# A change to a kernel

A Trainium2 kernel in Tile for eight cores. Each change is traced through the code before it is run; then its result is given, and at the end why.

## The inputs

From the reference program:

~~~python
D_MODEL = 1024
BATCH = 1
SEQ = 512
DEPTH = 2
D_FF = 4 * D_MODEL
EPS = 1e-6
NEG_BIG = -1e30
M_HEADS = 4
M_DIM = D_MODEL // 16
M_WIDTH = M_HEADS * M_DIM
M_CONV = 4
M_CHUNK = 128
A_HEADS = 4
A_DIM = D_MODEL // 16
A_WIDTH = A_HEADS * 2 * A_DIM
ROT_DIM = A_DIM // 4
ROPE_THETA = 500000.0
Q_BLOCK = 128
H_HEADS = 4
H_DK = D_MODEL // 16
H_DV = D_MODEL // 16
H_WIDTH = H_HEADS * H_DV
H_CHUNK = 64
D_MIX = M_WIDTH + A_WIDTH + H_WIDTH
M_COLS = 4 * M_WIDTH + 2 * M_HEADS
A_COLS = 3 * A_WIDTH
H_COLS = 4 * H_WIDTH
D_IN = M_COLS + A_COLS + H_COLS
kernel_name = 'hymba_style_mlstm_diffattn_hgrn2'
_drawn_inputs = setup_float32
def setup_float32(seed: int = 0) -> dict:
    key = jax.random.key(0)
    ks = jax.random.split(key, 20)
    f32 = jnp.float32
    nrm = lambda k, shp, s: jax.random.normal(k, shp, f32) * s
    f_bias = jnp.broadcast_to(jnp.linspace(3.0, 6.0, M_HEADS, dtype=f32), (DEPTH, M_HEADS))
    mlstm_gate_b = jnp.stack([nrm(ks[4], (DEPTH, M_HEADS), 0.1), f_bias + nrm(ks[5], (DEPTH, M_HEADS), 0.1)], axis=1)
    return {
        'x': jax.random.normal(ks[0], (BATCH, SEQ, D_MODEL), f32),
        'norm1_g': 1.0 + nrm(ks[1], (DEPTH, D_MODEL), 0.02),
        'w_in': nrm(ks[2], (DEPTH, D_MODEL, D_IN), D_MODEL ** -0.5),
        'mlstm_conv_w': nrm(ks[3], (DEPTH, M_CONV, 2 * M_WIDTH), M_CONV ** -0.5),
        'mlstm_gate_b': mlstm_gate_b,
        'mlstm_norm_g': 1.0 + nrm(ks[6], (DEPTH, M_DIM), 0.02),
        'diff_q_norm_g': 1.0 + nrm(ks[7], (DEPTH, A_DIM), 0.02),
        'diff_k_norm_g': 1.0 + nrm(ks[8], (DEPTH, A_DIM), 0.02),
        'diff_lambda': nrm(ks[9], (DEPTH, 4, A_DIM), 0.1),
        'diff_subln_g': 1.0 + nrm(ks[10], (DEPTH, 2 * A_DIM), 0.02),
        'hgrn_lb_param': nrm(ks[11], (DEPTH, H_HEADS * H_DK), 1.0),
        'hgrn_norm_g': 1.0 + nrm(ks[12], (DEPTH, H_DV), 0.02),
        'w_out': nrm(ks[13], (DEPTH, D_MIX, D_MODEL), D_MIX ** -0.5),
        'norm2_g': 1.0 + nrm(ks[14], (DEPTH, D_MODEL), 0.02),
        'w_up': nrm(ks[15], (DEPTH, D_MODEL, D_FF), D_MODEL ** -0.5),
        'w_down': nrm(ks[16], (DEPTH, D_FF, D_MODEL), D_FF ** -0.5),
    }
def setup_float32(seed=0):
    import zlib
    import numpy as np
    out = dict(_drawn_inputs(seed))
    spreads = {}
    factors = {'mlstm_norm_g': 8.0,
     'diff_q_norm_g': 4.968,
     'diff_k_norm_g': 4.705,
     'diff_subln_g': 4.471,
     'hgrn_lb_param': 3.101,
     'hgrn_norm_g': 8.0}
    for name, (base, spread) in spreads.items():
        noise = np.random.default_rng([zlib.crc32(name.encode()), seed]).standard_normal(out[name].shape)
        drawn = base * np.exp(spread * noise) if base else spread * noise
        out[name] = __import__('jax').numpy.asarray(drawn.astype(out[name].dtype))
    for name, factor in factors.items():
        out[name] = (out[name] * factor).astype(out[name].dtype)
    return out
def setup_inputs():
    return {k: jnp.asarray(v).astype(jnp.bfloat16) for k, v in setup_float32(0).items()}
~~~

## The kernel

This version passes the check below. Parts that the changes do not touch are left out, as marked.

~~~python
import math
import ml_dtypes
import numpy as np
import concourse.bass as bass
import concourse.tile as tile
from concourse import mybir
AF = mybir.ActivationFunctionType
ALU = mybir.AluOpType
AX = mybir.AxisListType
BF = mybir.dt.bfloat16
F32 = mybir.dt.float32
G8 = [list(range(8))]
T = 512
EPS = 1e-6
DBG = None
LEVELS = [64, 32, 16, 8, 4, 2, 1]
def input_shard_spec():
    c8 = ("core_a", "core_b", "hbm")
    return {
        "w_out": (None, None, c8),
        "w_up": (None, None, c8),
        "w_down": (None, c8, None),
    }
def _consts():
# ... lines 25 to 51 left out
    for m in LEVELS:
        bt = t // (2 * m)
        piv = bt * 2 * m + m - 1
        lv[m] = np.where(t > piv, (u > piv) & (u <= t), (u > t) & (u <= piv)).astype(np.float32)
        masks.append(((u // (2 * m)) == bt) & (t > piv) & (u <= piv))
    masks.append(u == t)
    small = np.stack([m.astype(np.float32) for m in masks[2:]])
    small = small.reshape(6, 4, 32, 4, 32)[:, range(4), :, range(4), :]
    small = small.transpose(0, 2, 1, 3).reshape(128, 6 * 32)
    bm = np.repeat(np.kron(np.eye(4), np.ones((32, 1))), 32, axis=1)
    suf = (u > t).astype(np.float32)
    inc = (u <= t).astype(np.float32)
    c["B"] = np.concatenate(
        [lv[64], lv[32], lv[16], lv[8], lv[4], lv[2], lv[1], suf, lv[4], lv[2], lv[1], inc]
        + [small, small, bm]
        + [np.where(u > t, 1e30, 0.0).astype(np.float32)],
        axis=1,
    ).astype(bf)
    c["F"] = np.concatenate([np.eye(128), inc], axis=1).astype(np.float32)
    return c
def kernel(tc, ins, outs):
    nc = tc.nc
    C = _consts()
    pid = nc.partition_id()
    h4 = pid % 4
    def dump(name, ap):
        if DBG is not None:
            shp = list(ap.shape)
            d = nc.dram_tensor("dbg_" + name, shp, ap.dtype)
            DBG.append(("dbg_" + name, shp))
            nc.sync.dma_start(out=d[:] if len(shp) == 2 else d[:, :, :], in_=ap)
    with tc.tile_pool(name="sb", bufs=1) as sb, tc.tile_pool(name="wk", bufs=2) as wk, tc.tile_pool(
        name="ps", bufs=8, space=bass.MemoryType.PSUM
    ) as ps, tc.manual_schedule(engines={mybir.EngineType.PE, mybir.EngineType.SP}):
        nc.scalar.preload_act_table_set("natural_log_exp_and_others")
        def pt(name):
            return ps.tile([128, 512], F32, name=name, tag="b")
        def ptb(name):
            return ps.tile([128, 1024], BF, name=name, tag="b")
        V, S, PE, POOL = nc.vector, nc.scalar, nc.tensor, nc.gpsimd
        x_ap = ins["x"]
        xin = sb.tile([128, 4, 1024], BF, name="xin", tag="part")
        xo = sb.tile([128, 4, 128], BF, name="xo")
        cid = sb.tile([128, 128], BF, name="cid")
        spg = sb.tile([8, 128], BF, name="spg")
        spo = sb.tile([4, 128], BF, name="spo")
        nc.sync.dma_start(out=cid[:], in_=nc.inline_tensor(C["ident"], name="c_ident")[:, :])
        nc.sync.dma_start(out=spg[0:8, :], in_=ins["norm1_g"][0].rearrange("(k p) -> k p", p=128))
        for b in range(4):
            nc.sync.dma_start(out=xin[:, b, :], in_=x_ap[0, b * 128 : (b + 1) * 128, :])
        sp = sb.tile([16, 128], BF, name="sp")
        nc.vector.memset(sp[:], 0.0)
        rowp = sb.tile([1, 768], BF, name="rowp")
        nc.gpsimd.memset(rowp[:], 0.0)
        win = [sb.tile([128, 8, 514], BF, name=f"win{l}") for l in range(2)]
        wo = [sb.tile([128, 8, 128], BF, name=f"wo{l}") for l in range(2)]
        wu = [sb.tile([128, 8, 512], BF, name=f"wu{l}") for l in range(2)]
        wd = [sb.tile([128, 4, 1024], BF, name=f"wd{l}") for l in range(2)]
        cA = sb.tile([128, 384], BF, name="cA")
        cB = sb.tile([128, 17 * 128], BF, name="cB")
        cT = cB[:, 0:2048].bitcast(F32)
        trif = sb.tile([128, 128], F32, name="trif")
        cT_d = nc.inline_tensor(C["T"], name="c_T")
        cA_d = nc.inline_tensor(C["A"], name="c_A")
        cB_d = nc.inline_tensor(C["B"], name="c_B")
        cF_d = nc.inline_tensor(C["F"], name="c_F")
        def load_win(l):
            w = ins["w_in"][l].rearrange("(k p) c -> p k c", p=128)
            def piece(dst, base, stride, n):
                nc.sync.dma_start(out=win[l][:, :, dst : dst + n], in_=w[:, :, bass.ds(h4 * stride + base, n)])
            return piece
        def load_win_a(l):
            piece = load_win(l)
            for j in (1, 0, 2):
                piece(128 * j, 1032 + 512 * j, 128, 128)
        def load_win_b(l):
            piece = load_win(l)
            for dst, base in (
                (0, 0), (64, 256), (128, 2568), (192, 2824), (256, 768), (320, 3336), (386, 512), (450, 3080),
            ):
                piece(dst, base, 64, 64)
            piece(384, 1024, 1, 1)
            piece(385, 1028, 1, 1)
        def load_rest(l):
            woap = ins["w_out"][l]
            nc.sync.dma_start(out=wo[l][:, 0:4, :], in_=woap[256:768, :].rearrange("(s p) c -> p s c", p=128))
            nc.sync.dma_start(out=wo[l][0:64, 4:8, :], in_=woap[0:256, :].rearrange("(s p) c -> p s c", p=64))
            nc.sync.dma_start(out=wo[l][64:128, 4:8, :], in_=woap[768:1024, :].rearrange("(s p) c -> p s c", p=64))
            nc.sync.dma_start(out=wu[l][:], in_=ins["w_up"][l].rearrange("(k p) c -> p k c", p=128))
            nc.sync.dma_start(out=wd[l][:], in_=ins["w_down"][l].rearrange("(k p) c -> p k c", p=128))
        with tc.If(pid < 4) as cmp:
            POOL.memset(win[1][:, :, 384:514], 0.0)
            load_win_a(0)
            nc.sync.dma_start(out=cA[:], in_=cA_d[:, :])
# ... lines 146 to 153 left out
        with cmp.Else():
            load_win_b(0)
            nc.sync.dma_start(out=trif[:], in_=cF_d[:, 128:256])
            nc.sync.dma_start(out=cB[:], in_=cB_d[:, :])
            nc.gpsimd.dma_start(
                out=rowp[:, 384:388],
                in_=ins["mlstm_gate_b"].rearrange("(o l) a h -> o (l a) h", o=1)[:, :, bass.ds(h4, 1)],
            )
            for hf in range(2):
                nc.gpsimd.dma_start(
                    out=sp[0:8, hf * 64 : hf * 64 + 64],
                    in_=ins["mlstm_conv_w"].rearrange("l j c -> (l j) c")[:, bass.ds(h4 * 64 + hf * 256, 64)],
                )
                nc.gpsimd.dma_start(
                    out=sp[8:10, hf * 64 : hf * 64 + 64], in_=ins["hgrn_lb_param"][:, bass.ds(h4 * 64, 64)]
                )
            nc.gpsimd.dma_start(out=rowp[:, 0:128], in_=ins["mlstm_norm_g"].rearrange("(o l) d -> o (l d)", o=1))
            nc.gpsimd.dma_start(out=rowp[:, 128:256], in_=ins["hgrn_norm_g"].rearrange("(o l) d -> o (l d)", o=1))
            for l in range(2):
                nc.gpsimd.dma_start(
                    out=rowp[:, 256 + 64 * l : 320 + 64 * l],
                    in_=ins["hgrn_lb_param"][l : l + 1, bass.ds(h4 * 64, 64)],
                )
        nc.sync.dma_start(out=spo[0:2, :], in_=ins["norm2_g"][:, bass.ds(pid * 128, 128)])
        nc.sync.dma_start(out=spo[2:4, :], in_=ins["norm1_g"][:, bass.ds(pid * 128, 128)])
        nc.sync.dma_start(
            out=xo[:], in_=x_ap[0, :, bass.ds(pid * 128, 128)].rearrange("(b p) c -> p b c", p=128)
        )
        load_rest(0)
        ones = sb.tile([128, 128], BF, name="ones")
        V.memset(ones[:], 1.0)
        onesf = sb.tile([128, 128], F32, name="onesf")
        V.memset(onesf[:], 1.0)
        epst = sb.tile([128, 1], F32, name="epst")
        V.memset(epst[:], EPS)
        nrow = sb.tile([1, 512], F32, name="nrow")
        POOL.memset(nrow[:], -1e30)
        scol = sb.tile([128, 1], F32, name="scol")
        V.memset(scol[0:64, :], 1.0)
        V.memset(scol[64:128, :], 0.125)
        zr = sb.tile([128, 4], F32, name="zr")
        V.memset(zr[:], 0.0)
        p = ptb("spgt")
        PE.transpose(p[:, 0:8], spg[:], cid[0:8, 0:8])
        gcol = sb.tile([128, 12], F32, name="gcol")
        V.tensor_copy(gcol[:, 0:8], p[:, 0:8])
        identf = sb.tile([128, 128], F32, name="identf")
        V.tensor_copy(identf[:], cid[:])
        sst = sb.tile([128, 4], F32, name="sst0")
        def first_stats():
            for b in range(4):
                xsq = wk.tile([128, 1024], BF, name="xsq", tag="xsq", bufs=1)
                S.activation(xsq[:], xin[:, b, :], AF.Square, accum_out=sst[:, b : b + 1])
        def x_tiles(nm):
            return [sb.tile([128, 8, 260], BF, name=f"x{nm}h{h}", tag=f"xall{h}", bufs=2) for h in range(2)]
        def xtok(xa, k, b):
            return xa[b // 2][:, k, 128 * (b % 2) : 128 * (b % 2) + 128]
        xall = x_tiles("0")
        xres = sb.tile([128, 512], F32, name="xres0")
        def first_res():
            p = ptb("xot")
            for b in range(4):
                PE.transpose(p[:, b * 128 : (b + 1) * 128], xo[:, b, :], cid[:])
            PE.transpose(p[:, 512:516], spo[:], cid[0:4, 0:4])
            V.tensor_copy(xres[:], p[:, 0:512])
            V.tensor_copy(gcol[:, 8:12], p[:, 512:516])
        def first_x(xlo=None):
            for k in range(8):
                p = ptb(f"xt{k}")
                g = gcol[:, k : k + 1]
                for b in range(4):
                    PE.transpose(p[:, b * 128 : (b + 1) * 128], xin[:, b, k * 128 : (k + 1) * 128], cid[:])
                for h in range(2):
                    ph = p[:, 256 * h : 256 * h + 256]
# ... lines 228 to 234 left out
        pc = sb.tile([128, 16], F32, name="pc")
        rb = sb.tile([128, 768], F32, name="rb")
        nlam = sb.tile([128, 2], F32, name="nlam")
        def small_cols():
            p = ptb("spt")
            PE.transpose(p[:, 0:16], sp[:], cid[0:16, 0:16])
            V.tensor_copy(pc[:], p[:, 0:16])
        def small_rows(n):
            for a in range(0, n, 512):
                m = min(512, n - a)
                p = pt("rbp")
                PE.matmul(p[:, 0:m], ones[0:1, :], rowp[:, a : a + m], start=True, stop=True)
                S.copy(rb[:, a : a + m], p[:, 0:m])
        def params_a():
# ... lines 249 to 251 left out
            lp = sb.tile([128, 4, 64], F32, name="lp")
            rl = rb[:, 0:512].rearrange("p (a two d) -> p a two d", two=2, d=64)
            POOL.tensor_tensor(lp[:], rl[:, :, 0, :], rl[:, :, 1, :], op=ALU.mult)
            ls = sb.tile([128, 4], F32, name="ls")
            V.tensor_reduce(ls[:], lp[:], axis=AX.X, op=ALU.add)
            S.activation(ls[:], ls[:], AF.Exp)
            for l in range(2):
                V.tensor_tensor(nlam[:, l : l + 1], ls[:, 2 * l + 1 : 2 * l + 2], ls[:, 2 * l : 2 * l + 1], op=ALU.subtract)
                li = 0.8 - 0.6 * math.exp(-0.3 * l)
                V.tensor_scalar(nlam[:, l : l + 1], nlam[:, l : l + 1], -li, None, op0=ALU.add)
                POOL.tensor_scalar(
                    rb[:, 512 + 128 * l : 640 + 128 * l], rb[:, 512 + 128 * l : 640 + 128 * l], 1.0 - li, None, op0=ALU.mult
                )
        def lower_bound(p0, p1, shape, nm):
            mx = sb.tile(shape, F32, name=nm + "mx")
            e = [sb.tile(shape, F32, name=f"{nm}e{i}") for i in range(2)]
# ... lines 268 to 274 left out
            lb = sb.tile(shape, F32, name=nm + "lb")
            om = sb.tile(shape, F32, name=nm + "om")
            V.tensor_tensor(lb[:], e[1][:], mx[:], op=ALU.mult)
            V.tensor_tensor(om[:], e[0][:], mx[:], op=ALU.mult)
            return lb, om
        def rstd_act(out, in_, scale, eps=True):
            if eps:
                S.activation(out, in_, AF.Ln, scale=scale, bias=epst[0 : in_.shape[0], :])
            else:
                S.activation(out, in_, AF.Ln, scale=scale)
            S.activation(out, out, AF.Exp, scale=-0.5)
        def rstd_into(r, ss, power, hs=slice(0, 4)):
            S.activation(r[:, hs], ss[:, hs], AF.Ln, scale=1.0 / 1024, bias=epst[:])
            S.activation(r[:, hs], r[:, hs], AF.Exp, scale=power)
        def token_rstd(ss, nm, power):
            r = sb.tile([128, 4], F32, name="tr" + nm, tag="tr")
            rstd_into(r, ss, power)
            return r
        def diag4(cols, nm):
            d = sb.tile([128, 4, 128], F32, name="d4" + nm, tag="d4")
            V.tensor_tensor(
                d[:], identf[:].unsqueeze(1).to_broadcast([128, 4, 128]),
                cols[:].unsqueeze(2).to_broadcast([128, 4, 128]), op=ALU.mult,
            )
            return d[:].rearrange("p b t -> p (b t)")
        def rank_sum(xh, ss, h):
            V.tensor_reduce(
                ss[:, 2 * h : 2 * h + 2], xh[:, :, 256:260].rearrange("p r (a b) -> p b r a", a=2), axis=AX.XY, op=ALU.add
            )
        def project(p, w, c0, xa, h, extra=None):
            hs = slice(256 * h, 256 * h + 256)
            for k in range(8):
                PE.matmul(p[:, hs], w[:, k, c0 : c0 + 128], xa[h][:, k, 0:256], start=k == 0, stop=extra is None and k == 7)
                if extra is not None:
                    PE.matmul(p[:, hs], w[:, k, c0 : c0 + 128], extra[h][:, k, :], start=False, stop=k == 7)
        def project_tok(w, xa, b):
            p = pt("ptok")
            for k in range(8):
                PE.matmul(p[:, 0:322], xtok(xa, k, b), w[:, k, 192:514], start=k == 0, stop=k == 7)
            return p
        def mixer_a(l, xa, sst, mixT, sfx, pre=None):
            w = win[l]
            xlo = None
            if l == 0:
                xlo = [sb.tile([128, 8, 256], BF, name=f"xlo{h}", tag=f"gath{h}") for h in range(2)]
# ... lines 320 to 323 left out
            if l == 0:
# ... lines 325 to 329 left out
                rc = sb.tile([128, 4], F32, name="rc0a", tag="rc")
# ... lines 331 to 337 left out
            e4 = sb.tile([128, 4], F32, name="e4" + sfx, tag="Ae4")
# ... lines 339 to 344 left out
            for j, p_ in ((1, pk), (0, pq)):
                us[j] = wk.tile([128, 512], F32, name="qu", tag="f0", bufs=2)
                S.copy(us[j][:], p_[:])
                sqs[j] = wk.tile([128, 512], BF, name="qsq", tag="qsq", bufs=2)
                S.activation(sqs[j][:], us[j][:], AF.Square)
                pgs[j] = wk.tile([128, 128], F32, name="pg", tag="pg", bufs=2)
                POOL.tensor_scalar(pgs[j][:], perm, g0[j], None, op0=ALU.mult)
            qf = sb.tile([128, 512], F32, name="qf" + sfx, tag="Aqf")
            kf = sb.tile([128, 512], F32, name="kf" + sfx, tag="Akf")
            mk = pt("mk")
            PE.matmul(mk[:], onesf[:], ed, start=True, stop=False)
            rots = {1: pt("rot1")}
            PE.matmul(rots[1][:], pgs[1][:], us[1][:], start=True, stop=True)
            PE.matmul(mk[:], bo, sqs[1][:], start=False, stop=True)
            rk = wk.tile([128, 512], F32, name="qr", tag="f3", bufs=1)
            rstd_act(rk[:], mk[:], 1.0, eps=False)
            rots[0] = pt("rot0")
            PE.matmul(rots[0][:], pgs[0][:], us[0][:], start=True, stop=True)
            mq = pt("mq")
            for b in range(4):
                PE.matmul(mq[:, 2 * b : 2 * b + 2], sqs[0][:, b * 128 : (b + 1) * 128], bo[:, 0:128:64], start=True, stop=True)
            qs = sb.tile([128, 4, 2], F32, name="qs" + sfx, tag="Aqs")
            V.tensor_tensor(
                qs[:], mq[:, 0:8].rearrange("p (b c) -> p b c", c=2), e4[:].unsqueeze(2).to_broadcast([128, 4, 2]), op=ALU.add
            )
            rstd_act(qs[:], qs[:], 1.0, eps=False)
            for j in (1, 0):
                t1 = wk.tile([128, 512], F32, name="t1", tag="f1", bufs=2)
                V.scalar_tensor_tensor(t1[:], us[j][:], g0[j], cosT, op0=ALU.mult, op1=ALU.mult)
                t2 = wk.tile([128, 512], F32, name="t2", tag="f2", bufs=2)
                V.tensor_tensor(t2[:], rots[j][:], sinT, op=ALU.mult)
                V.tensor_tensor((qf, t1)[j][:], t1[:], t2[:], op=ALU.add)
                if j == 1:
                    V.tensor_tensor(kf[:], t1[:], rk[:], op=ALU.mult)
            v = sb.tile([128, 4, 128], BF, name="v" + sfx, tag="Av")
            if l == 1:
                for b in range(2):
                    S.activation(v[:, b, :], ptoks[b][:, 64:192], AF.Copy, scale=rc[:, b : b + 1])
            pv = pt("pv")
            for b in range(2 * l, 4):
                for k in range(8):
                    PE.matmul(
                        pv[:, b * 128 : (b + 1) * 128], xtok(xa, k, b), w[:, k, 256:384],
                        start=k == 0, stop=k == 7,
                    )
            for b in range(2 * l, 4):
                S.activation(v[:, b, :], pv[:, b * 128 : (b + 1) * 128], AF.Copy, scale=rc[:, b : b + 1])
            def scores(i):
                n = (i + 1) * 128
                es, dgs = [], []
                for c in range(2):
                    s = pt("psc")
                    cb = 64 * c
                    PE.matmul(s[:, 0:n], qf[cb : cb + 64, i * 128 : n], kf[cb : cb + 64, 0:n], start=True, stop=False)
                    PE.matmul(s[:, i * 128 : n], cid[:], neg, start=False, stop=True)
                    mx = wk.tile([128, 1], F32, name="mx", tag="mx", bufs=8)
                    V.tensor_reduce(mx[:], s[:, 0:n], axis=AX.X, op=ALU.max, negate=True)
                    e = wk.tile([128, 512], BF, name="e", tag="e", bufs=6)
                    sm = wk.tile([128, 1], F32, name="sm", tag="sm", bufs=8)
                    qsc = qs[:, i, c : c + 1]
                    V.tensor_tensor(mx[:], mx[:], qsc, op=ALU.mult)
                    S.activation(e[:, 0:n], s[:, 0:n], AF.Exp, bias=mx[:], scale=qsc, accum_out=sm[:])
                    V.reciprocal(sm[:], sm[:])
                    dg = wk.tile([128, 128], BF, name="dgr", tag="dgr", bufs=6)
                    if c == 0:
                        V.tensor_scalar(dg[:], cid[:], sm[:], None, op0=ALU.mult)
                    else:
                        V.tensor_scalar(dg[:], cid[:], sm[:], nlam[:, l : l + 1], op0=ALU.mult, op1=ALU.mult)
                    es.append(e)
                    dgs.append(dg)
                return es, dgs
            def values(i, es, dgs):
                n = (i + 1) * 128
                ap_ = pt("pat")
                for j in range(i + 1):
                    js = slice(j * 128, (j + 1) * 128)
                    for c in range(2):
                        PE.matmul(ap_[:, js], es[c][:, js], dgs[c][:], start=c == 0, stop=c == 1)
                at = wk.tile([128, 512], BF, name="at", tag="at")
                if i % 2 == 0:
                    S.copy(at[:, 0:n], ap_[:, 0:n])
                else:
                    V.tensor_copy(at[:, 0:n], ap_[:, 0:n])
                o = pt("po")
                for j in range(i + 1):
                    PE.matmul(o[:, 0:128], at[:, j * 128 : (j + 1) * 128], v[:, j, :], start=j == 0, stop=j == i)
                osq = wk.tile([128, 128], F32, name="osq", tag="f4")
                ss = wk.tile([128, 1], F32, name="ss", tag="ss")
                S.activation(osq[:], o[:, 0:128], AF.Square, accum_out=ss[:])
                rstd_act(ss[:], ss[:], 1.0 / 128)
                tok = wk.tile([128, 128], BF, name="tok", tag="Atok")
                V.scalar_tensor_tensor(
                    tok[:], o[:, 0:128], ss[:], rb[:, 512 + 128 * l : 640 + 128 * l], op0=ALU.mult, op1=ALU.mult
                )
                return tok
            def out_t(i, tok):
                p = ptb("mt")
                PE.transpose(p[:, 0:128], tok[:], cid[:])
                V.tensor_copy(mixT[:, i * 128 : (i + 1) * 128], p[:, 0:128])
            order = [1, 0, 3, 2]
            pend, toks = [], []
            for i in order:
                sc = scores(i)
                if pend:
                    j_, sc_ = pend.pop()
                    toks.append((j_, values(j_, *sc_)))
                pend.append((i, sc))
                if len(toks) > 1:
                    out_t(*toks.pop(0))
            j_, sc_ = pend.pop()
            toks.append((j_, values(j_, *sc_)))
            for t_ in toks:
                out_t(*t_)
        def mixer_b(l, xa, sst, mixT, sfx, pre=None):
            w = win[l]
            if l == 0:
                first_x()
                first_stats()
                pm, pqf = pt("pmqk"), pt("pqf")
                for p_, c0 in ((pm, 0), (pqf, 128)):
                    for h in range(2):
                        project(p_, w, c0, xa, h)
                first_res()
                rc = sb.tile([128, 4], F32, name="rc0b", tag="rc")
                rstd_into(rc, sst, -0.5)
                ptoks = []
            else:
                (pm, pqf), ptoks, rc = pre
                rank_sum(xa[1], sst, 1)
                rstd_into(rc, sst, -0.5, slice(2, 4))
            cmask2 = cB[:, 1536:1920].rearrange("p (a t) -> p a t", a=12)
            bmask = cB[:, 1920:2048].rearrange("p (a t) -> p a t", a=4)
            negm = cB[:, 2048:2176]
            def st(shape, dt, nm, **kw):
                return sb.tile(shape, dt, name=nm + sfx, tag="B" + nm, **kw)
            rd = diag4(rc, "b" + sfx)
            x3 = st([128, 4, 192], F32, "x3")
            vh = st([128, 4, 2, 65], BF, "vh")
            gi = st([128, 4, 2], F32, "gi")
            POOL.memset(vh[:, :, :, 64:65], 1.0)
            for b in range(4):
                p = ptoks[b] if b < len(ptoks) else project_tok(w, xa, b)
                rcb = rc[:, b : b + 1]
                V.tensor_scalar(gi[:, b, :], p[:, 192:194], rcb, None, op0=ALU.mult)
# ... lines 489 to 505 left out
            prs = pt("prs")
            PE.matmul(prs[:], onesf[:], rd, start=True, stop=True)
            rsb = sb.tile([128, 512], F32, name="rsb" + sfx, tag="Brsb")
            S.copy(rsb[:], prs[:])
# ... lines 510 to 512 left out
            pF = pt("pF")
            PE.matmul(pF[:, 0:4], trif[:], lfm[:], start=True, stop=False)
            PE.matmul(pF[:, 0:4], onesf[:], lfc[:], start=False, stop=True)
            Fc = st([128, 4], F32, "Fc")
            V.tensor_copy(Fc[:], pF[:, 0:4])
# ... lines 518 to 524 left out
            ub = st([128, 516], BF, "ub")
            POOL.memset(ub[:, 0:3], 0.0)
            V.tensor_tensor(ub[:, 3:515], pm[:], rsb[:], op=ALU.mult)
            dg = st([128, 4, 128], BF, "dg")
            for j in range(4):
                POOL.tensor_scalar(dg[:, j, :], cid[:], pc[:, 4 * l + j : 4 * l + j + 1], None, op0=ALU.mult)
            pcv = pt("pcv")
            for j in range(4):
# ... lines 533 to 552 left out
            xc = wk.tile([128, 512], F32, name="xc", tag="f1", bufs=2)
            V.tensor_scalar(xc[:], pcv[:], -40.0, None, op0=ALU.max)
            Lc = wk.tile([128, 512], F32, name="Lc", tag="f1", bufs=2)
            S.activation(Lc[:], xc[:], AF.Exp, scale=-1.0)
            S.activation(Lc[:], Lc[:], AF.Ln, bias=1.0)
            S.activation(Lc[:], Lc[:], AF.Exp, scale=-1.0)
            qk = st([64, 512], BF, "qk")
            kb = st([64, 512], BF, "kb")
            V.scalar_tensor_tensor(kb[:], xc[64:128, :], scol[64:128, :], Lc[64:128, :], op0=ALU.mult, op1=ALU.mult)
            V.tensor_tensor(qk[:], xc[0:64, :], Lc[0:64, :], op=ALU.mult)
            xqf = wk.tile([128, 2, 256], F32, name="xqf", tag="f2", bufs=2)
            for h in range(2):
                hs, ts = slice(64 * h, 64 * h + 64), slice(256 * h, 256 * h + 256)
                for a in range(2):
                    as_ = slice(64 * a, 64 * a + 64)
                    V.tensor_tensor(xqf[hs, a, :], pqf[as_, ts], rsb[as_, ts], op=ALU.mult)
            V.tensor_scalar(xqf[:], xqf[:], -40.0, None, op0=ALU.max)
            Lq = wk.tile([128, 2, 256], F32, name="Lq", tag="f2", bufs=2)
            S.activation(Lq[:], xqf[:], AF.Exp, scale=-1.0)
            S.activation(Lq[:], Lq[:], AF.Ln, bias=1.0)
            V.tensor_tensor(Lq[:, 1, :], Lq[:, 1, :], xqf[:, 1, :], op=ALU.add)
            S.activation(Lq[:], Lq[:], AF.Exp, scale=-1.0)
            q2 = st([128, 256], BF, "q2")
            k2 = st([128, 256], BF, "k2")
            V.tensor_tensor(q2[:], Lq[:, 0, :], xqf[:, 0, :], op=ALU.mult)
            if l == 0:
                V.tensor_copy(k2[:], Lq[:, 1, :])
            else:
                V.tensor_scalar(k2[:], Lq[:, 1, :], omc[0][:], None, op0=ALU.mult)
            E = st([128, 2, 8, 128], BF, "E")
            EC = st([128, 256], BF, "EC")
            def decay(j):
                ea, eb = pt("ea"), pt("eb")
                for h in range(2):
                    c = 2 * h + j
                    hs = slice(64 * h, 64 * h + 64)
                    cols_b = 512 if j == 0 else 1024
                    for dst, co in ((ea, 0), (eb, cols_b)):
                        PE.matmul(dst[hs, :], lh[:, c, :], cB[:, co : co + 512], start=True, stop=False)
                        PE.matmul(dst[hs, :], ll[:, c, :], cB[:, co : co + 512], start=False, stop=True)
                S.activation(E[:, j, 0:4, :], ea[:].rearrange("p (a t) -> p a t", a=4), AF.Exp)
                S.activation(E[:, j, 4:8, :], eb[:].rearrange("p (a t) -> p a t", a=4), AF.Exp)
            decay(0)
            pMb, pMd = pt("pMb"), pt("pMd")
            PE.matmul(pMb[:], ones[0:1, :], mrow[:], start=True, stop=True)
            PE.matmul(pMd[:], ones[0:1, :], mrow[:], start=True, stop=False)
            for b in range(4):
                PE.matmul(pMd[:, 128 * b : 128 * b + 128], cid[:], negm, start=False, stop=b == 3)
            decay(1)
            ec = pt("ec")
            SUF, INC = cB[:, 896:1024], cB[:, 1408:1536]
            for h, j, mats in (
                (0, 0, ((0, SUF), (1, ones[:]))),
                (0, 1, ((1, SUF),)),
                (1, 0, ((2, INC),)),
                (1, 1, ((3, INC), (2, ones[:]))),
            ):
                hs = slice(64 * h, 64 * h + 64)
                terms = [(t_, c, m) for c, m in mats for t_ in (lh, ll)]
                for n, (t_, c, m) in enumerate(terms):
                    PE.matmul(ec[hs, j * 128 : j * 128 + 128], t_[:, c, :], m, start=n == 0, stop=n == len(terms) - 1)
            S.activation(EC[:], ec[:, 0:256], AF.Exp)
            Ps = []
            for j in range(4):
                n = (4 - j) * 128
                W = wk.tile([128, 512], F32, name="W", tag="f0", bufs=2)
                S.activation(W[:, 0:128], pMd[:, 128 * j : 128 * j + 128], AF.Exp, scale=-1.0, bias=gc[:, j : j + 1])
                if j < 3:
                    S.activation(W[:, 128:n], pMb[:, 128 * (j + 1) :], AF.Exp, scale=-1.0, bias=gc[:, j : j + 1])
                s = pt("pS")
                PE.matmul(s[:, 0:n], kb[:, 128 * j : 128 * j + 128], qk[:, 128 * j :], start=True, stop=True)
                P = st([128, 512], BF, f"P{j}")
                V.tensor_tensor(P[:, 0:n], s[:, 0:n], W[:, 0:n], op=ALU.mult)
                Ps.append(P)
            mo = pt("mo")
            mv = mo[:, 0:260].rearrange("p (b d) -> p b d", b=4)
# ... lines 629 to 631 left out
            X = st([128, 2, 8, 128], BF, "X")
            qv = q2[:].rearrange("p (j t) -> p j t", j=2)
            kv = k2[:].rearrange("p (j t) -> p j t", j=2)
            for li, m in enumerate(LEVELS):
                eng = POOL if m in (16, 2) else V
                for side, src in ((0, kv), (1, qv)):
                    sl = lambda a: a.rearrange("p j (b s m) -> p j b s m", s=2, m=m)[:, :, :, side, :]
# ... lines 639 to 641 left out
            XC = st([64, 256], BF, "XC")
            XQ = st([64, 256], BF, "XQ")
# ... lines 644 to 648 left out
            sgo = st([128, 4, 64], F32, "sgo")
            POOL.tensor_tensor(
                sgo[:], s3[:, :, 64:128], rb[:, 64 * l : 64 * l + 64].unsqueeze(1).to_broadcast([128, 4, 64]), op=ALU.mult
            )
            sgg = st([128, 4, 64], F32, "sgg")
            POOL.tensor_tensor(sgg[:], s3[:, :, 128:192], x3[:, :, 128:192], op=ALU.mult)
            POOL.tensor_tensor(
                sgg[:], sgg[:], rb[:, 128 + 64 * l : 192 + 64 * l].unsqueeze(1).to_broadcast([128, 4, 64]), op=ALU.mult
            )
            tok = st([128, 4, 128], BF, "tok")
            AT = st([128, 2, 2, 128], BF, "AT")
            def intra(h):
# ... lines 661 to 664 left out
                for j in range(2):
                    PE.matmul(pav[0:64, j, 64:128], X[hs, j, 0, 0:64], X[hs, j, 0, 64:128], start=True, stop=True)
                    for b in (0, 64):
                        PE.matmul(
                            pav[b : b + 32, j, b + 32 : b + 64], X[hs, j, 1, b : b + 32], X[hs, j, 1, b + 32 : b + 64],
                            start=True, stop=True,
                        )
                    for li in range(6):
                        for b in range(0, 128, 32):
# ... lines 674 to 676 left out
                            else:
                                a_, b_ = kv[hs, j, bs], qv[hs, j, bs]
                            PE.matmul(pdv[bs, j, li, :], a_, b_, start=True, stop=True)
                md = wk.tile([128, 2, 6, 32], F32, name="md", tag="f5", bufs=2)
                V.tensor_tensor(
# ... lines 682 to 684 left out
                cd = wk.tile([128, 2, 32], F32, name="cd", tag="f6", bufs=2)
# ... lines 686 to 694 left out
            OB = st([128, 6, 128], BF, "OB")
            def inter(h):
                hs = slice(64 * h, 64 * h + 64)
                pb = pt("pB")
                PE.matmul(pb[:, 0:128], X[hs, 0, 7, :], X[hs, 1, 7, :], start=True, stop=True)
                S.copy(OB[:, h, :], pb[:, 0:128])
            def cross():
                pb2 = pt("pB2")
                for s in range(2):
                    PE.matmul(pb2[:, 256 * s : 256 * s + 256], XC[:, 128 * s : 128 * s + 128], XQ[:], start=True, stop=True)
                S.copy(OB[:, 2:6, :], pb2[:].rearrange("p (a t) -> p a t", a=4))
            off = {1: [(0, 0)], 2: [(2, 0), (4, 1)], 3: [(1, 2), (3, 0), (5, 1)]}
            def output(h):
                ho = pt("ho")
                for i in (2 * h, 2 * h + 1):
                    terms = [(AT[:, h, i % 2, :], i)] + [(OB[:, o_, :], s) for o_, s in off.get(i, [])]
                    for n, (a_, s) in enumerate(terms):
                        PE.matmul(
                            ho[:, 64 * (i % 2) : 64 * (i % 2) + 64], a_, vh[:, s, 1, 0:64], start=n == 0, stop=n == len(terms) - 1
                        )
                bs = slice(2 * h, 2 * h + 2)
# ... lines 716 to 718 left out
                for j in range(2):
# ... lines 720 to 722 left out
                    )
            def out_t(h):
                p = ptb("mt")
                for j in range(2):
                    PE.transpose(p[:, j * 128 : (j + 1) * 128], tok[:, 2 * h + j, :], cid[:])
                V.tensor_copy(mixT[:, 256 * h : 256 * h + 256], p[:, 0:256])
            inter(0)
# ... lines 730 to 733 left out
            for b in range(4):
                PE.matmul(pmc[:, b : b + 1], mrow[:, 128 * b : 128 * b + 128], ones[0:1, 0:1], start=True, stop=True)
            enm = st([128, 4], F32, "enm")
            V.tensor_tensor(enm[:], pmc[:, 0:4], Fc[:], op=ALU.add)
# ... lines 738 to 755 left out
            intra(1)
            out_t(0)
            output(1)
            out_t(1)
        def gather(cc, sem, dst, src):
            return cc.remote_dma_broadcast_einops(dst[:], src, remote_sem=sem, repeat="R p f -> S p R f")
        def send_x(cc, sem, xr, gain, dst, nm, h):
            xb = sb.tile([128, 260], BF, name=f"xb{nm}{h}", tag=f"xb{h}")
            sq = wk.tile([128, 256], BF, name="sq", tag="sq")
            S.activation(sq[:], xr, AF.Square)
            V.tensor_scalar(xb[:, 0:256], xr, gain, None, op0=ALU.mult)
            p = pt("pss")
            for b in range(2):
                PE.matmul(p[:, b : b + 1], sq[:, b * 128 : (b + 1) * 128], ones[:, 0:1], start=True, stop=True)
            V.tensor_copy(xb[:, 256:258], p[:, 0:2])
            V.tensor_tensor(xb[:, 258:260], p[:, 0:2], xb[:, 256:258], op=ALU.subtract)
            return gather(cc, sem, dst, xb[:])
        lbr, omr, omc = [], [], []
        pre = None
        for l in range(2):
            mixT = sb.tile([128, 512], BF, name=f"mixT{l}", tag="mixT")
            with tc.If(pid < 4) as cmp:
                mixer_a(l, xall, sst, mixT, f"A{l}", pre)
                if l == 0:
                    load_win_a(1)
            with cmp.Else():
                mixer_b(l, xall, sst, mixT, f"B{l}", pre)
                if l == 0:
                    load_win_b(1)
                    b_, o_ = lower_bound(rb[:, 256:320], rb[:, 320:384], [128, 64], "lbr")
                    lbr.append(b_)
                    omr.append(o_)
                    omc.append(lower_bound(pc[:, 8:9], pc[:, 9:10], [128, 1], "lbc")[1])
            dump(f"mix{l}", mixT[:])
            if l == 0:
                load_rest(1)
            HS = [slice(0, 256), slice(256, 512)]
            xres2 = sb.tile([128, 512], F32, name=f"xres2{l}", tag="xres2")
            mixall = [sb.tile([128, 8, 256], BF, name=f"mixall{l}{h}", tag=f"gath{h}") for h in range(2)]
            x2 = x_tiles(f"m{l}")
            with tc.collective(replica_groups=G8, shared_outs=[t[:] for t in mixall + x2], sems=4) as cc:
                incs = [gather(cc, cc.sems[h], mixall[h], mixT[:, HS[h]]) for h in range(2)]
                incx = []
                for h in range(2):
                    cc.wait_inc(cc.sems[h], incs[h], acquire=[mixall[h][:]])
                    p = pt("pwo")
                    for k in range(8):
                        PE.matmul(p[:, 0:256], wo[l][:, k, :], mixall[h][:, k, :], start=k == 0, stop=k == 7)
                    V.tensor_tensor(xres2[:, HS[h]], p[:, 0:256], xres[:, HS[h]], op=ALU.add)
                    incx.append(send_x(cc, cc.sems[2 + h], xres2[:, HS[h]], gcol[:, 8 + l : 9 + l], x2[h], f"b{l}", h))
                for h in range(2):
                    cc.wait_inc(cc.sems[2 + h], incx[h], acquire=[x2[h][:]])
            dump(f"x1{l}", xres2[:])
            ss2 = sb.tile([128, 4], F32, name=f"ss2{l}", tag="ss2")
            act = sb.tile([128, 4, 512], BF, name=f"act{l}", tag="act")
            part = sb.tile([128, 2, 8, 256], BF, name=f"part{l}", tag="part")
            def up(h):
                rank_sum(x2[h], ss2, h)
                for m in range(4):
                    p = pt("pup")
                    for k in range(8):
                        PE.matmul(
                            p[:, 0:256], wu[l][:, k, 128 * m : 128 * m + 128], x2[h][:, k, 0:256], start=k == 0, stop=k == 7
                        )
                    r = wk.tile([128, 256], BF, name="r", tag="r")
                    S.activation(r[:], p[:, 0:256], AF.Relu)
                    V.tensor_tensor(act[:, m, HS[h]], r[:], r[:], op=ALU.mult)
            def down(h, between=None):
                for m in range(8):
                    if between is not None and m == 5:
                        between()
                    p = pt("pdn")
                    for k in range(4):
                        PE.matmul(
                            p[:, 0:256], wd[l][:, k, 128 * m : 128 * m + 128], act[:, k, HS[h]], start=k == 0, stop=k == 3
                        )
                    if m % 2 == 0:
                        V.tensor_copy(part[:, h, m, :], p[:, 0:256])
                    else:
                        S.copy(part[:, h, m, :], p[:, 0:256])
            def reduce(h, out):
                p = pt("psum")
                for k in range(8):
                    PE.matmul(p[:, 0:256], cid[:], prt[h][:, k, :], start=k == 0, stop=k == 7)
                y = wk.tile([128, 256], F32, name="y", tag="y")
                V.tensor_tensor(y[:], p[:, 0:256], rs2[:, HS[h]], op=ALU.mult)
                V.tensor_tensor(out, y[:], xres2[:, HS[h]], op=ALU.add)
            prt = [sb.tile([128, 8, 256], BF, name=f"prt{l}{h}", tag=f"gath{h}") for h in range(2)]
            if l == 0:
                xres = sb.tile([128, 512], F32, name=f"xresn{l}", tag="xresn")
                xall = x_tiles(f"n{l}")
                sst = sb.tile([128, 4], F32, name="sst1")
# ... lines 848 to 853 left out
            with tc.collective(replica_groups=G8, shared_outs=[t[:] for t in prt] + [t[:] if l == 0 else t for t in dsts], sems=4) as cc:
                s_ = cc.sems
                def exchange(h):
                    return cc.remote_dma_broadcast_einops(prt[h][:], part[:, h, :, :], remote_sem=s_[h], rearrange="R p S f -> S p R f")
                incf = {}
                def finish(h):
                    if l == 0:
                        reduce(h, xres[:, HS[h]])
                        def send():
                            incf[h] = send_x(cc, s_[2 + h], xres[:, HS[h]], gcol[:, 11:12], xall[h], f"c{l}", h)
                        return send
                    xb = sb.tile([128, 256], BF, name=f"xf{h}", tag=f"xb{h}")
                    reduce(h, xb[:])
                    def send():
                        p = ptb("pfin")
                        for b in range(2):
                            PE.transpose(p[:, b * 128 : (b + 1) * 128], xb[:, b * 128 : (b + 1) * 128], cid[:])
                        fo = sb.tile([128, 2, 128], BF, name=f"fo{h}")
                        V.tensor_copy(fo[:], p[:, 0:256].rearrange("p (b d) -> p b d", b=2))
                        incf[h] = cc.remote_dma_broadcast_einops(
                            fin[h], fo[:], remote_sem=s_[2 + h], repeat="R p b d -> S p b (R d)"
                        )
                    return send
                def first_half():
                    rank_sum(xall[0], sst, 0)
                    rc = sb.tile([128, 4], F32, name="rc1", tag="rc")
                    rstd_into(rc, sst, -0.5, slice(0, 2))
                    pf = [pt("pre0"), pt("pre1")]
                    project(pf[0], win[1], 0, xall, 0)
                    return pf, [], rc
# ... lines 884 to 888 left out
                prs = pt("prs2")
                PE.matmul(prs[:], onesf[:], rd, start=True, stop=True)
                rs2 = sb.tile([128, 512], F32, name=f"rs2{l}", tag="rs2")
                S.copy(rs2[:], prs[:])
# ... lines 893 to 905 left out
                if l == 0:
                    for b in range(2):
                        pre[1].append(project_tok(win[1], xall, b))
                cc.wait_inc(s_[3], incf[1], acquire=[dsts[1][:] if l == 0 else dsts[1]])
            if l == 0:
# ... lines 911 to 914 left out
~~~

## The check

Each version is built for the chip and then run in the instruction-level simulator with its race detector on. The run must end, and the outputs must be finite and agree with the reference within bounds. A version can fail by a data race, a semaphore race, a deadlock, NaN or inf, wrong values, a read of memory that it has not written, or a refusal by the build. The simulator fills memory that was never written with NaN and refuses most reads of bytes that still belong to an earlier tile. Tile gives a tile its slot at its first write; tiles of one tag take their slots in the order in which the code first writes them, while other ready work may be reordered; a deadlock over slots is found when the kernel is built.

## Change 1, to the kernel above

~~~diff
--- before.py
+++ after.py
@@ -89,6 +89,9 @@
         def ptb(name):
             return ps.tile([128, 1024], BF, name=name, tag="b")
         V, S, PE, POOL = nc.vector, nc.scalar, nc.tensor, nc.gpsimd
+        def warm(n, p):
+            for _ in range(n):
+                PE.matmul(p[:], cid[:], filler[:], start=True, stop=True)
         x_ap = ins["x"]
         xin = sb.tile([128, 4, 1024], BF, name="xin", tag="part")
         xo = sb.tile([128, 4, 128], BF, name="xo")
@@ -182,6 +185,8 @@
         load_rest(0)
         ones = sb.tile([128, 128], BF, name="ones")
         V.memset(ones[:], 1.0)
+        filler = sb.tile([128, 512], BF, name="filler")
+        POOL.memset(filler[:], 1.0)
         onesf = sb.tile([128, 128], F32, name="onesf")
         V.memset(onesf[:], 1.0)
         epst = sb.tile([128, 1], F32, name="epst")
@@ -389,11 +394,12 @@
                     )
             for b in range(2 * l, 4):
                 S.activation(v[:, b, :], pv[:, b * 128 : (b + 1) * 128], AF.Copy, scale=rc[:, b : b + 1])
-            def scores(i):
+            def scores(i, idle=0):
                 n = (i + 1) * 128
                 es, dgs = [], []
                 for c in range(2):
                     s = pt("psc")
+                    warm(idle * (1 - c), s)
                     cb = 64 * c
                     PE.matmul(s[:, 0:n], qf[cb : cb + 64, i * 128 : n], kf[cb : cb + 64, 0:n], start=True, stop=False)
                     PE.matmul(s[:, i * 128 : n], cid[:], neg, start=False, stop=True)
@@ -413,9 +419,10 @@
                     es.append(e)
                     dgs.append(dg)
                 return es, dgs
-            def values(i, es, dgs):
+            def values(i, es, dgs, idle=0):
                 n = (i + 1) * 128
                 ap_ = pt("pat")
+                warm(idle, ap_)
                 for j in range(i + 1):
                     js = slice(j * 128, (j + 1) * 128)
                     for c in range(2):
@@ -441,20 +448,18 @@
                 p = ptb("mt")
                 PE.transpose(p[:, 0:128], tok[:], cid[:])
                 V.tensor_copy(mixT[:, i * 128 : (i + 1) * 128], p[:, 0:128])
-            order = [1, 0, 3, 2]
-            pend, toks = [], []
-            for i in order:
-                sc = scores(i)
-                if pend:
-                    j_, sc_ = pend.pop()
-                    toks.append((j_, values(j_, *sc_)))
-                pend.append((i, sc))
-                if len(toks) > 1:
-                    out_t(*toks.pop(0))
-            j_, sc_ = pend.pop()
-            toks.append((j_, values(j_, *sc_)))
-            for t_ in toks:
-                out_t(*t_)
+            sc1 = scores(1, 4)
+            sc0 = scores(0)
+            sc3 = scores(3)
+            t1_ = values(1, *sc1)
+            t0_ = values(0, *sc0)
+            sc2 = scores(2)
+            out_t(1, t1_)
+            out_t(0, t0_)
+            t3_ = values(3, *sc3, 2)
+            t2_ = values(2, *sc2)
+            out_t(3, t3_)
+            out_t(2, t2_)
         def mixer_b(l, xa, sst, mixT, sfx, pre=None):
             w = win[l]
             if l == 0:
@@ -581,8 +586,9 @@
                 V.tensor_scalar(k2[:], Lq[:, 1, :], omc[0][:], None, op0=ALU.mult)
             E = st([128, 2, 8, 128], BF, "E")
             EC = st([128, 256], BF, "EC")
-            def decay(j):
+            def decay(j, idle=0):
                 ea, eb = pt("ea"), pt("eb")
+                warm(idle, ea)
                 for h in range(2):
                     c = 2 * h + j
                     hs = slice(64 * h, 64 * h + 64)
@@ -592,7 +598,7 @@
                         PE.matmul(dst[hs, :], ll[:, c, :], cB[:, co : co + 512], start=False, stop=True)
                 S.activation(E[:, j, 0:4, :], ea[:].rearrange("p (a t) -> p a t", a=4), AF.Exp)
                 S.activation(E[:, j, 4:8, :], eb[:].rearrange("p (a t) -> p a t", a=4), AF.Exp)
-            decay(0)
+            decay(0, 4)
             pMb, pMd = pt("pMb"), pt("pMd")
             PE.matmul(pMb[:], ones[0:1, :], mrow[:], start=True, stop=True)
             PE.matmul(pMd[:], ones[0:1, :], mrow[:], start=True, stop=False)
@@ -813,6 +819,8 @@
                 rank_sum(x2[h], ss2, h)
                 for m in range(4):
                     p = pt("pup")
+                    if h == 0 and m == 0:
+                        warm(6, p)
                     for k in range(8):
                         PE.matmul(
                             p[:, 0:256], wu[l][:, k, 128 * m : 128 * m + 128], x2[h][:, k, 0:256], start=k == 0, stop=k == 7
~~~

### Trace

**Step 1, the hunks in order.**
1. `warm(n, p)` is added: n matmuls of `cid` by `filler` into all of `p`, each start and stop.
2. `filler`, [128,512] BF in `sb`, 1024 bytes per partition, is set by POOL.
3. `scores(i, idle=0)` gains `warm(idle * (1 - c), s)` on a `psc` bank.
4. `values(..., idle=0)` gains `warm(idle, ap_)` on `pat`.
5. The `order` loop becomes a straight sequence. It touches tags `b`, `mx`, `sm`, `e`, `dgr`, `at`, `f4`, `ss`, `Atok`.
6. `decay(j, idle=0)` gains `warm(idle, ea)`; `decay(0, 4)` is called.
7. `up` gains `warm(6, p)` at h == 0, m == 0.

**Step 2, `warm` and its names.** Is `filler` bound and written before a read? The closure looks it up at call time. `filler = sb.tile(...)` and `POOL.memset(filler[:], 1.0)` stand in `kernel` before `mixer_a`, `mixer_b` and `up` are called, outside any `If`. PE reads it under that name, and Tile orders that read after the memset. `cid` is filled by the first DMA, and later transposes use it already. The memset waits on no PE work, so it closes no cycle.

**Step 3, operand legality.** The stationary operand is [128,128] BF, the moving operand [128,512] BF, and the output [128,512] F32 in PSUM: 512 × 4 = 2048 bytes, one bank. The Trainium skill's PSUM page puts the limit of one matmul at exactly that. All warmed tiles (`psc`, `pat`, `ea`, `pup`) come from `pt`, which is F32, none from `ptb`. GpSimd writes only SBUF here. The growth of 1 KiB is small, so no space sum is formed.

**Step 4, do warm values leak into `psc`?** For `scores(1, 4)`: c=0 gives 4 warm matmuls, c=1 gives 0. After the fourth, 512 columns of the bank hold 1.0 with bits set. Then `PE.matmul(s[:, 0:n], ..., start=True, stop=False)` with n = 256 clears the bits of the bank and overwrites 0:256. `PE.matmul(s[:, i * 128 : n], ..., start=False, stop=True)` adds on 128:256, whose bits the real matmul just set. The max and the Exp read `s[:, 0:n]` only. Columns 256:512 keep 1.0 and nobody reads them.

Could the K=128 warm matmul and the K=64 real matmul collide as different row tiles? For c=0 the real one uses rows 0 to 63, which lie inside the warm one's rows, so the two are not disjoint tiles running side by side. The skill also states that matmuls start and complete in program order.

**Step 5, `pat`.** `values(3, *sc3, 2)` makes 2 warm matmuls, then j = 0..3. Each j starts with c=0 `start=c == 0` on its 128 columns and adds c=1. The start of j=1 clears bits in the whole bank, but j=0's group is finished and data stays. All 512 columns are overwritten, n = 512, before `at` reads them.

**Step 6, `ea`.** Four warm matmuls fill 128 partitions. For h=0, `dst[hs, :]` covers partitions 0:64, all 512 columns, start=True, then an add; h=1 does the same on 64:128. Every warmed element is overwritten before the Exp reads `ea`. Quadrants 0,1 and 2,3 are cleared separately by their own starts. `decay(1)` runs none.

**Step 7, `pup`.** Six warm matmuls, then k=0 `start=k == 0` overwrites 0:256 and k=1..7 add. Relu reads `p[:, 0:256]`. Where `up(0)` is called is in omitted lines; the warm matmuls need only `filler`, `cid` and the bank taken at that spot.

**Step 8, the new order: `e` and `dgr`.** Three score pairs are now live before any `values`: 2 + 2 + 2 = 6 `e` tiles against `bufs=6`, and 6 `dgr` against `bufs=6`. `scores(2)` needs slots 7 and 8, that is, the two of sc1; their last readers are the `pat` matmuls of `values(1, *sc1)`, which come earlier in the PE order. So does the fourth pair wait on something behind it? No: after `values(1)` and `values(0)` four are free, and sc3 plus sc2 hold four.

`mx` is finished with the Exp and `sm` with the `dg` op. Their 8 slots cover all eight uses of one call.

**Step 9, `Atok`, `at`, `ss`, `f4`, two buffers each.** `t1_` and `t0_` fill both `Atok` slots. The third `tok`, from `values(3)`, needs `t1_` released: `out_t(1, t1_)` is written before `t3_ = values(3, *sc3, 2)`. The fourth needs `out_t(0, t0_)`, also earlier. `at` of block 3 needs `at` of block 1, whose readers are the `po` matmuls of `values(1)`. `osq` and `ss` end inside their own call. No ring runs forward in PE order.

**Step 10, PSUM banks.** With PE under `manual_schedule`, the `b` tiles are first written as coded: psc ×6, pat, po, pat, po, psc ×2, mt ×2, pat, po, pat, po, mt ×2. Could eight banks jam? The ninth from the first psc is the second `pat`; it needs an earlier bank back. The first psc is released by its max and Exp, which depend on `qf`, `kf`, `qs`, and an `e` slot, all available without later PE work. Each `pat` is released by the copy into `at`, each `po` by the Square and the `tok` op, each `mt` by the copy into `mixT`. Every release follows from PE instructions already issued. The preceding `pv`, `mq` and `rot` tiles likewise have consumers that need nothing after `scores(1)`. The warm matmuls take no tile of their own.

**Step 11, values of the reordered part.** Every pair is consumed with its own index: sc1 with 1, sc0 with 0, sc3 with 3, sc2 with 2. `out_t` writes `mixT` columns 128:256, 0:128, 384:512 and 256:384, so all four blocks are written once before the send. `v` is complete before `scores(1)` in code order. The removed loop carried no explicit wait. The fresh names `t1_`, `t0_` do not shadow `t1`.

**Step 12, cross-engine access.** A warm matmul is the first write of a reused bank. The previous tile's ACT or DVE readers must finish first, and the slot dependency attaches to that first write, whichever matmul it is. The real matmul follows on PE in order, and ACT or DVE reads wait on the last PE write. No new engine pair is unordered.

**Step 13, weighing.** No fault was found. The riskiest access is the `e`/`dgr` demand of three live pairs, exactly six slots, closed by `t1_ = values(1, *sc1)` standing before `sc2 = scores(2)`. The dummy results are closed by each real group's start=True. The forecast is that the version passes, with the remainder of doubt on the omitted lines.

Verdict before the run: it passes the check (chance of passing: 92 in 100).

### Result

The version passed the check.

## Why change 1 passed

A near version deadlocked:

~~~text
concourse.bass_interp.DeadlockException: Deadlock detected!
Tile eb_2084 (needed by I-2087, InstMatmult from kernel.py::598) is waiting for a slot of tag 'b' of pool 'ps' (bufs=7); all of that tag's slots are held by ea_2083, pMb_2075, pMd_2076, pre0_1582, pre1_1583, ptok_1623, ptok_1632.
Tile W_2123 (needed by I-2124, InstActivation from kernel.py::627) is waiting for a slot of tag 'f0' of pool 'wk' (bufs=2); all of that tag's slots are held by W_2109, W_2116.
If the tiles on a line above must be live at the same time, raise bufs= for their tag or give some of them another tag.
[cut]
~~~

From that version to this one (the hunks that bear on the fault; 8 others are left out):

~~~diff
--- before.py
+++ after.py
@@ -82,5 +82,5 @@
             nc.sync.dma_start(out=d[:] if len(shp) == 2 else d[:, :, :], in_=ap)
     with tc.tile_pool(name="sb", bufs=1) as sb, tc.tile_pool(name="wk", bufs=2) as wk, tc.tile_pool(
-        name="ps", bufs=7, space=bass.MemoryType.PSUM
+        name="ps", bufs=8, space=bass.MemoryType.PSUM
     ) as ps, tc.manual_schedule(engines={mybir.EngineType.PE, mybir.EngineType.SP}):
         nc.scalar.preload_act_table_set("natural_log_exp_and_others")
@@ -90,8 +90,7 @@
             return ps.tile([128, 1024], BF, name=name, tag="b")
         V, S, PE, POOL = nc.vector, nc.scalar, nc.tensor, nc.gpsimd
-        idle = ps.tile([128, 512], F32, name="idle", tag="idle", bufs=1)
-        def warm(n):
+        def warm(n, p):
             for _ in range(n):
-                PE.matmul(idle[:], cid[:], filler[:], start=True, stop=True)
+                PE.matmul(p[:], cid[:], filler[:], start=True, stop=True)
         x_ap = ins["x"]
         xin = sb.tile([128, 4, 1024], BF, name="xin", tag="part")
~~~

The deciding place is layer 1's `mixer_b`, at the second `decay`. By the message, `pre0`, `pre1` and two `ptok` tiles hold banks there. They are written before the `If`; that they stay held until the arm ends is likely, as the message shows the holding but not its reason. `pMb`, `pMd` and `ea, eb = pt("ea"), pt("eb")` bring the demand to 4 + 2 + 2 = 8, exactly `bufs=8`.

The near version gave one bank to `idle`, tag "idle", `bufs=1`, and left tag `b` with `bufs=7`. The message lists seven holders and `eb_2084` waiting. None comes back: the four from before the `If` stay held, `ea` still awaits its own h=1 matmuls, which stand behind those of `eb`, and the `W` Exps release `pMb` and `pMd`. The message shows both `W` slots held by `W_2109` and `W_2116`, with `W_2123` waiting. Each `W` frees after `V.tensor_tensor(P[:, 0:n], s[:, 0:n], W[:, 0:n], op=ALU.mult)`, which needs a `pS` matmul. PE is under `manual_schedule`, so `pS` stands behind the `eb` matmuls.

Here `warm(n, p)` writes into the banks that the real groups use anyway, so the eighth stays in tag `b`. Each real group's start=True overwrites the dummy sums before a read. The rule, from the message and the slot rule under the check: tiles live together may not exceed their tag's slots. Tile found the cycle while building, so nothing reached a chip.

The trace in hindsight. The deciding fact is in step 10, "The warm matmuls take no tile of their own"; steps 4 to 7 correctly close the overwriting.

The deciding count is missing. Step 6 traces values in `ea` but not banks, and step 10 walks `mixer_a` alone, as if eight banks were free. On layer 1 the near message shows four held in `mixer_b`; the same in `mixer_a` is likely, not run. Step 13 therefore named the six `e`/`dgr` slots as riskiest, although decay's eight of eight leaves no slack either and is where the near version stopped.

Step 7 rests on a left-out call of `up`, and step 10's `pv`, `mq` and `rot` sentence on partly left-out `mixer_a`. The pass settles both for the build and the simulator.

To carry over. When filler matmuls are added to a kernel whose PSUM pool takes all eight banks, check whether they take a bank of their own, and count the live tiles in every arm, including those written before the `If`.
